# A change to a kernel

A Trainium2 kernel in Tile. Each change is traced through the code before it is run; then its result is given, and at the end why.

## The inputs

From the reference program:

~~~python
D_MODEL = 2048
BATCH = 1
SEQ = 256
DEPTH = 2
CHUNK = 64
N_META = 16
Q_BLOCK = 128
N_MIXERS = 2
RMS_EPS = 1e-6
DA_HEADS = 8
DA_HEAD_DIM = D_MODEL // (2 * DA_HEADS)
DA_V_DIM = 2 * DA_HEAD_DIM
ROPE_THETA = 500000.0
ROPE_DIM = DA_HEAD_DIM // 4
POOL_WINDOWS = (2, 4, 8, 16)
POOL_GROUPS = len(POOL_WINDOWS)
POOL_GROUP_DIM = D_MODEL // POOL_GROUPS
N_ATTN_LAYERS = (DEPTH + 1) // 2
N_POOL_LAYERS = DEPTH // 2
DEPTH_2 = 1
PLE_DIM = 256
NORM_EPS = 1e-6
RW_HEADS = 16
RW_HEAD_DIM = 64
RW_WIDTH = RW_HEADS * RW_HEAD_DIM
RW_DECAY_LORA = 64
RW_A_LORA = 64
RW_GATE_LORA = 160
RW_GN_EPS = 64e-5
RW_COLS = 3 * RW_WIDTH + RW_DECAY_LORA + RW_A_LORA + RW_GATE_LORA
RW_SPLITS = (RW_WIDTH, 2 * RW_WIDTH, 3 * RW_WIDTH, 3 * RW_WIDTH + RW_DECAY_LORA, 3 * RW_WIDTH + RW_DECAY_LORA + RW_A_LORA)
MLA_HEADS = 8
MLA_Q_RANK = 512
MLA_KV_RANK = 512
MLA_NOPE = 128
MLA_ROPE = 64
MLA_V = 128
MLA_COLS = MLA_Q_RANK + MLA_KV_RANK + MLA_ROPE
ROPE_BASE = 10000.0
D_FF = 5632
def setup_inputs(seed=0):
    out = dict(first_inputs(seed))
    for name, value in second_inputs(seed + 1).items():
        if name != "x":
            out[name + "_2"] = value
    return out
def setup_inputs(seed=0):
    import zlib
    import numpy as np
    out = dict(_drawn_inputs(seed))
    spreads = {}
    factors = {'pre_mix_norm_2': 2.904,
     'rw_w2_2': 8.0,
     'rw_k_k_2': 7.636,
     'rw_lnx_w_2': 35.959,
     'rw_lnx_b_2': 36.711,
     'mla_q_norm_2': 8.0,
     'mla_kv_norm_2': 8.0,
     'post_mix_norm_2': 5.35,
     'pre_ffn_norm_2': 4.68,
     'conv_b_2': 4.758,
     'post_ffn_norm_2': 22.845,
     'ple_norm_2': 30.396}
    for name, (base, spread) in spreads.items():
        noise = np.random.default_rng([zlib.crc32(name.encode()), seed]).standard_normal(out[name].shape)
        drawn = base * np.exp(spread * noise) if base else spread * noise
        out[name] = __import__('jax').numpy.asarray(drawn.astype(out[name].dtype))
    for name, factor in factors.items():
        out[name] = (out[name] * factor).astype(out[name].dtype)
    return out
~~~

## The kernel

This version passes the check below. Parts that the changes do not touch are left out, as marked.

~~~python
import heapq
import math
from collections import deque
from contextlib import ExitStack
import numpy as np
import concourse.bass as bass
import concourse.tile as tile
from concourse import mybir
from concourse._compat import with_exitstack
F32 = mybir.dt.float32
F32R = mybir.dt.float32r
I32 = mybir.dt.int32
# ... lines 13 to 18 left out
KT = 16
S = 256
# ... lines 21 to 23 left out
FF = 5632
NF = FF // 128
CB = 8
NCHUNK = 6240 // CB
RC = 32
# ... lines 29 to 33 left out
def vector_table():
    t, n = {}, 0
    for name, cnt in [
        ("pre0", 16), ("pre1", 16), ("post0", 16), ("post1", 16), ("lam", 4), ("subln", 2),
        ("pscale", 16), ("premix", 16), ("mu", 27), ("w0", 8), ("a0", 8), ("kk", 8), ("ka", 8),
        ("rk", 8), ("lnw", 8), ("lnb", 8), ("qn", 4), ("kvn", 4), ("postmix", 16),
# ... lines 40 to 61 left out
class Flow:
# ... lines 63 to 70 left out
    def spawn(self, gen, lane=None, delay=0):
        if lane is None:
            self.push(gen, None, self.now + delay)
            return
        q = self.lanes.setdefault(lane, deque())
        q.append(gen)
        if len(q) == 1:
            self.push(gen, lane, self.now + delay)
    def step(self):
        due, _, gen, lane = heapq.heappop(self.heap)
        self.now = max(self.now, due)
        try:
            n = next(gen)
# ... lines 84 to 91 left out
    def tick(self, n):
        to = self.now + n
        while self.heap and self.heap[0][0] <= to:
            self.step()
        self.now = max(self.now, to)
# ... lines 97 to 105 left out
class Weights:
    def __init__(self, nc, dram, raw, hi, lo, ahead, dma_ahead):
        self.nc, self.dram = nc, dram
        self.praw, self.phi, self.plo = raw, hi, lo
# ... lines 110 to 112 left out
        self.raw, self.hi, self.lo = {}, {}, {}
# ... lines 114 to 120 left out
            t = self.praw.tile([128, CB * 128], F32, tag="raw", name=f"raw{i}")
# ... lines 122 to 124 left out
    def split_to(self, n):
        while self.done < min(n, NCHUNK):
# ... lines 127 to 132 left out
            for i in range(self.parts):
                s = rng(i * w, w)
                self.nc.scalar.activation(hi[:, s], raw[:, s], AF.Copy)
# ... lines 136 to 139 left out
    def next(self, spec):
        i = len(self.plan)
        self.plan.append(spec)
        c, b = divmod(i, CB)
        if b == 0:
            self.hi.pop(c - 1, None)
            self.lo.pop(c - 1, None)
            self.split_to(max(c + self.ahead, c + 1))
            self.load_to(min(c + self.dma_ahead, self.done + 3))
            self.ahead = min(self.ahead + 1, self.most)
        s = rng(b * 128, 128)
        return self.hi[c][:, s], self.lo[c][:, s]
class Acc:
    def __init__(self, ps):
        self.ps = ps
        self.free = False
# ... lines 156 to 158 left out
def trunk_kernel(ctx, tc, out, wdram, vecs, consts, h0, pT, positions, upto=None):
    nc = tc.nc
    ctx.enter_context(tc.manual_schedule())
    def pool(name, bufs=1, space=None, stack=ctx):
# ... lines 163 to 167 left out
    praw = pool("praw", 4)
# ... lines 169 to 176 left out
    W = Weights(nc, wdram, praw, phi, plo, 5, 9)
    F = Flow()
# ... lines 179 to 182 left out
    h = hp.tile([128, KT, L1], F32, name="h")
    nc.sync.dma_start(vec[:, 0:64], vecs[:, 0:64])
    for i in range(8):
        nc.sync.dma_start(h[:, rng(2 * i, 2), :], h0[:, rng(2 * i, 2), :])
        W.load_to(min(i + 1, 4))
        if i == 3:
            nc.sync.dma_start(cst, consts[:, :NCS])
    nc.sync.dma_start(vec[:, 64:], vecs[:, 64:NV])
    def C(name, n):
        return cst[:, rng(CST[name], n)]
    def V(name, i=0, n=1):
        return vec[:, rng(VEC[name] + i, n)]
    ident = C("ident", 128)
    ones = C("ones", 128)
    gX = cp.tile([128, 2, 2, S], F32R, name="gX")
    mhalf = cp.tile([128, 4], F32, name="mhalf")
    nc.gpsimd.memset(mhalf, -0.5)
    warm = cp.tile([128, 4], F32, name="warm")
    nc.scalar.activation(warm, mhalf, AF.Exp)
    over = {}
    for n in (D, 512):
        over[n] = cp.tile([128, 1], F32, name=f"over{n}")
        nc.gpsimd.memset(over[n], 1.0 / n)
    X = xp.tile([128, 2, KT, L1], F32R, name="X")
    ring = deque()
    def acc_tile():
        if len(ring) == 3:
            F.until(lambda: ring[0].free)
            ring.popleft()
        a = Acc(accp.tile([128, 512], F32, tag="acc", name="acc"))
        ring.append(a)
        return a
    def bg_tile(lane=0):
        return bgp[lane].tile([128, 512], F32, tag="bg", name="bg")
    def hi_of(hi, src, scale=1.0):
        nc.scalar.activation(hi, src, AF.Copy, scale=scale)
    def lo_of(lo, src, hi, scale=None):
        if scale is None:
            nc.vector.tensor_tensor(lo, src, hi.bitcast(F32), ALU.subtract)
        else:
            nc.vector.scalar_tensor_tensor(lo, src, scale, hi.bitcast(F32), ALU.mult, ALU.subtract)
    def triple(ps, spec, xh, xl, first, last):
        wh, wl = W.next(spec)
        nc.tensor.matmul(ps, lhsT=wh, rhs=xh, start=first, stop=False)
# ... lines 227 to 237 stand in the diff
            accs = [Acc(bg_tile(i // 2)) for i in range(len(tiles))]
        else:
            accs = [acc_tile() if i < 3 else Acc(bg_tile((i - 3) // 2)) for i in range(len(tiles))]
        ks = len(tiles[0][1])
        if lead:
            W.ahead = 2
        for k in range(lead):
            pre(k)
        for k in range(ks):
            if lead and k < ks - 2:
                W.ahead = 2
            if pre and k + lead < ks:
                pre(k + lead)
# ... lines 251 to 260 stand in the diff
            self.acc = sp.tile([128, L1], F32, tag=name, name=name, bufs=1)
            self.tail = None
            self.n = 0
        def add(self, src, last=False):
            T = self.T
            if self.n == 0:
                nc.scalar.activation(self.acc[:, :T], src, AF.Square)
            else:
                t = sp.tile([128, L1], F32, tag="tmp", name="sq", bufs=4)
                nc.scalar.activation(t[:, :T], src, AF.Square)
                if last:
                    self.tail = t
                else:
                    nc.gpsimd.tensor_tensor(self.acc[:, :T], self.acc[:, :T], t[:, :T], ALU.add)
            self.n += 1
    def rstd(box, sq, D_, eps, name, p=sp, waits=(0, 0, 0)):
        T = sq.T
        n = 68 if T == L1 else 128
        nt = T // n
        st = stp.tile([128, 512], F32, tag="st", name="st")
        for i, src in enumerate((sq.acc, sq.tail)):
            for j in range(nt):
                nc.tensor.matmul(st[:n, rng(i * nt + j, 1)], lhsT=src[:, rng(j * n, n)], rhs=over[D_],
                                 start=True, stop=True)
        yield waits[0]
        m = sp.tile([128, 4], F32, tag="rs_m", name="rs_m")
        nc.vector.tensor_copy(m[:n, :nt], st[:n, :nt])
        nc.vector.scalar_tensor_tensor(m[:n, :nt], st[:n, rng(nt, nt)], eps, m[:n, :nt], ALU.add, ALU.add)
        r = sp.tile([128, 4], F32, tag="rs_r", name="rs_r")
        nc.gpsimd.tensor_tensor(r[:n, :nt], m[:n, :nt], mhalf[:n, :nt], ALU.pow)
        yield waits[1]
        bc = stp.tile([128, 512], F32, tag="st", name="st_b")
        for j in range(nt):
            nc.tensor.matmul(bc[:, rng(j * n, n)], lhsT=r[:n, rng(j, 1)].to_broadcast([n, 128]),
                             rhs=ident[:n, :n], start=True, stop=True)
        yield waits[2]
        rb = p.tile([128, T], F32, tag=name, name=name, bufs=1)
        nc.scalar.activation(rb, bc[:, :T], AF.Copy)
        box.ps = bc[:, :T]
# ... lines 300 to 308 left out
    def break_(sq, px, n, dst):
        b = Box()
        g = rstd(b, sq, D, 1e-6, "rb")
        ps = [bg_tile(1), bg_tile(1)]
        def tile(i):
            for k in range(2):
                triple(ps[i // 2][:, rng(i % 2 * S, S)], wspec("w_ple_2", 4 * n + i)(k),
                       px[:, 0, k, :], px[:, 1, k, :], k == 0, k == 1)
        def out(i):
            t = dst(i)
            nc.scalar.activation(t, ps[i], AF.Copy, scale=0.5)
            for u in range(2) if n < 3 else ():
                nc.sync.dma_start(d_e[4 * n + 2 * i + u], t[:, rng(u * S, S)])
        def last():
# ... lines 323 to 325 left out
        next(g)
        tile(1)
        next(g)
        tile(2)
        out(0)
        next(g)
        tile(3)
        for _ in g:
            pass
        F.spawn(last(), delay=30)
        return b
    def wspec(name, m, cols=None):
        c = rng(m * 128, 128) if cols is None else cols
        return lambda k: (name, rng(k * 128, 128), c)
    def into_x(y, rb, hs, T, gain, sq, res=None, keep=None):
        ts = {}
        def product(k):
            if y is not None and k < KT:
                ts[k] = res.tile([128, T], F32, tag="res", name="res", bufs=3)
                eng, r = (nc.gpsimd, rb.v) if k % 2 else (nc.vector, rb.v if k else rb.ps)
                eng.tensor_tensor(ts[k], y[:, k, :], r, ALU.mult)
        def add(k):
            if k >= KT:
                return
            if y is not None:
                nc.vector.tensor_tensor(hs[:, k, :], hs[:, k, :], ts.pop(k), ALU.add)
            hi_of(X[:, 0, k, :T], hs[:, k, :], V(gain, k) if gain else 1.0)
            if sq is not None:
                sq.add(hs[:, k, :], k == KT - 1)
            if keep is not None and k % 2:
                nc.sync.dma_start(keep[:, rng(k - 1, 2), :], hs[:, rng(k - 1, 2), :])
        def rest(k):
            lo_of(X[:, 1, k, :T], hs[:, k, :], X[:, 0, k, :T], V(gain, k) if gain else None)
        state = [0, 0, 0]
        def run(k):
            if state[0] == 0:
                product(0)
                add(0)
                state[:2] = [1, 1]
            for i, (f, ahead) in enumerate(((product, 3), (add, 1), (rest, 0))):
                while state[i] <= min(k + ahead, KT - 1):
                    f(state[i])
                    state[i] += 1
        return run
# ... lines 370 to 378 stand in the diff
                      bg=group > 3)
        y = room()
        for m in range(KT):
            F.spawn(ev(accs[m] if m < group else mtile(wspec(name, m), xs, T), m))
        F.drain()
        return y, sq
    b1 = ExitStack()
    ao_p = pool("ao_p", 1, None, b1)
    AO = ao_p.tile([128, 2, KT, L1], F32R, name="AO")
    at = ExitStack()
    cons = pool("at_c", 1, None, at)
    ap2 = pool("at_2", 2, None, at)
    sq0 = Squares(L1, "sqacc")
    rb0 = Box()
    rtab = cons.tile([128, 2, L1], F32, name="rtab")
    nc.sync.dma_start(rtab, consts[:, NCS:].rearrange("p (i t) -> p i t", i=2))
    rcos = cons.tile([128, L1], F32, name="rcos")
    rsin = cons.tile([128, L1], F32, name="rsin")
    swp = []
    for i in range(2):
        t = cons.tile([128, L1], F32, name=f"swp{i}")
        nc.gpsimd.memset(t, 0.0)
        swp.append(t)
    swn = [0]
    LAM0 = 0.8 - 0.6 * math.exp(-0.3 * 0)
    nlam = cons.tile([128, 1], F32, name="nlam")
    subc = cons.tile([128, 2], F32, name="subc")
    def lam():
        lp = cons.tile([128, 2], F32, name="lp")
        for i in range(2):
            nc.vector.tensor_tensor(lp[:, rng(i, 1)], V("lam", 2 * i), V("lam", 2 * i + 1), ALU.mult)
        yield 20
        lps = stp.tile([128, 512], F32, tag="st", name="lps")
        nc.tensor.matmul(lps[:, :2], lhsT=ones, rhs=lp, start=True, stop=True)
        yield 20
        le = cons.tile([128, 2], F32, name="le")
        nc.scalar.activation(le, lps[:, :2], AF.Exp)
        nc.vector.tensor_tensor(nlam, le[:, 1:2], le[:, 0:1], ALU.subtract)
        nc.vector.tensor_scalar(nlam, nlam, -LAM0, None, ALU.add)
        nc.vector.tensor_scalar(subc, V("subln", 0, 2), 0.5 * (1.0 - LAM0), None, ALU.mult)
# ... lines 419 to 429 left out
    def attn_head(hd, q, k, v, res):
        vn = ap2.tile([128, 3, 256], F32, tag="vn", name="vn", bufs=1)
        for j, (o, n) in enumerate(KTL):
# ... lines 433 to 435 left out
            nc.scalar.activation(vn[:n, j, :], ps[:n, :256], AF.Copy)
# ... lines 437 to 447 left out
        for i in range(2):
# ... lines 449 to 452 left out
            for j in range(3):
                n = QT[j][1]
                nc.vector.tensor_reduce(mx[:n, rng(j, 1)], s[:n, rng(SO[j], QK[j])], AX.X, ALU.max)
# ... lines 456 to 459 left out
            for j in range(3):
                n = QT[j][1]
                nc.scalar.activation(e[:n, rng(SO[j], QK[j])], s[:n, rng(SO[j], QK[j])], AF.Exp,
                                     bias=mx[:n, rng(j, 1)], scale=SCALE1, accum_out=st[:n, j, rng(i, 1)])
# ... lines 464 to 494 left out
        nc.scalar.activation(aT[:72, 0:256], t1[:72, 0:256], AF.Copy)
        nc.scalar.activation(aT[:, 256:384], t1[:, 256:384], AF.Copy)
# ... lines 497 to 510 left out
        on = ap2.tile([128, 3, 256], F32, tag="on", name="on", bufs=1)
# ... lines 512 to 540 left out
    def aspec(kind, hd, i):
        base = {"q": 0, "k": D, "v": 2 * D, "g": 3 * D}[kind] + hd * 256 + i * 128
        return wspec("attn_w_in", 0, base + PERM_INV if kind in "qk" else rng(base, 128))
# ... lines 544 to 546 left out
    def attn_evict(kind, hd, i, a):
# ... lines 548 to 551 left out
        if kind in "qk":
# ... lines 553 to 559 left out
            a.free = True
            nc.gpsimd.tensor_tensor(z[0:48], z[0:48], w[0:48], ALU.add)
            t[tag] = z
        elif kind == "v":
# ... lines 564 to 566 left out
            a.free = True
            if i == 1:
                yield 24
                F.spawn(attn_head(hd, (t["q0"], t["q1"]), (t["k0"], t["k1"]), t["v"], res), 0)
        else:
            z = ap2.tile([128, L1], F32, tag="gz", name="gz", bufs=1)
            nc.vector.tensor_tensor(z, a.ps[:, :L1], rb0.v, ALU.mult)
            a.free = True
            yield 12
            th = ap2.tile([128, L1], F32, tag="gt", name="gt", bufs=1)
            nc.scalar.activation(th, z, AF.Tanh, scale=0.5)
# ... lines 578 to 596 left out
    def after0():
# ... lines 598 to 601 left out
        F.spawn(lam())
    xs0 = xlist(X, L1)
    G = 6
    pre0 = into_x(None, None, h, L1, "pre0", sq0)
    pre0(0)
    W.split_to(1)
    accs = mgroup([(aspec(*o), xs0, L1) for o in order[:G]], pre0, 2, lambda: F.spawn(after0()))
    for o, a in zip(order, accs):
        F.spawn(attn_evict(*o, a))
    for o in order[G:]:
        F.spawn(attn_evict(*o, mtile(aspec(*o), xs0, L1)))
    px = []
    def room0():
# ... lines 615 to 617 left out
        F.spawn(split_embed(px[0], yp.tile([128, 2, S], F32, name="pf0")))
        return yp.tile([128, KT, L1], F32, name="y")
    y, sq = out_proj("attn_w_out", xlist(AO, L1), L1, room0, "post0", lambda k: k in ao_done, 3)
    rp_ = pool("rp0", 1, None, b1)
    rb = break_(sq, px[0], 0, lambda i: rp_.tile([128, 2 * S], F32, name=f"e0{i}"))
    sq1 = Squares(L1, "sqacc2")
    rb1 = Box()
    xsu = xlist(X, L1)
    xsg = xlist(X, S, NM)
    utiles = [(wspec("pool_w_in", i), xsu, L1) for i in range(16)]
    gtiles = [(wspec("pool_w_in", 16 + i), xsg, S) for i in range(16)]
    accs = mgroup(utiles[:4] + gtiles[:1], into_x(y, rb, h, L1, "pre1", sq1, rp_), 3,
                  lambda: F.spawn(rstd(rb1, sq1, D, 1e-6, "rb2", waits=EASY)))
# ... lines 631 to 634 left out
    PO = po_p.tile([128, 2, KT, S], F32R, name="PO")
# ... lines 636 to 638 left out
    nc.vector.tensor_scalar(psc, V("pscale", 0, 16), 0.5, None, ALU.mult)
    po_done = set()
    def evict_u(a, gi, i, mix):
# ... lines 642 to 645 left out
        a.free = True
# ... lines 647 to 660 left out
    def evict_pg(a, i, sgs):
# ... lines 662 to 664 left out
        a.free = True
        yield 12
        th = pp.tile([128, S], F32, tag="pth", name="pth")
        nc.scalar.activation(th, z, AF.Tanh, scale=0.5)
# ... lines 669 to 672 left out
    def evict_po(a, m, sgs):
        yield 5
        while m % 4 not in sgs:
            yield 4
        t = pp.tile([128, S], F32, tag="pgo", name="pgo")
        nc.vector.scalar_tensor_tensor(t, a.ps[:, :S], psc[:, rng(m, 1)], sgs[m % 4], ALU.mult, ALU.mult)
        a.free = True
        hi_of(PO[:, 0, m, :], t)
        yield 16
        lo_of(PO[:, 1, m, :], t, PO[:, 0, m, :])
        po_done.add(m)
    mixes, gates = {}, {}
    def u_tiles(gi):
        mixes[gi] = pp.tile([128, 2, 4, S], F32R, tag="mix", name="mix")
        for i in range(4):
            m = 4 * gi + i
            a = accs[i] if gi == 0 else mtile(*utiles[m])
            F.spawn(evict_u(a, gi, i, mixes[gi]), 2 if gi == 0 else None)
    def g_tiles(gi):
        gates[gi] = {}
        for i in range(4):
            m = 4 * gi + i
            F.spawn(evict_pg(accs[4 + m] if m < 1 else mtile(*gtiles[m]), i, gates[gi]),
                    3 if gi == 0 else None)
    def o_tiles(gi):
        xm = xlist(mixes.pop(gi), S)
        for i in range(4):
            F.spawn(evict_po(mtile(
                lambda k: ("pool_w_group", rng(gi * 512 + k * 128, 128), rng(i * 128, 128)), xm, S),
                4 * gi + i, gates[gi]))
    u_tiles(0)
    g_tiles(0)
    for gi in range(4):
        if gi < 3:
            u_tiles(gi + 1)
        o_tiles(gi)
        if gi < 3:
            g_tiles(gi + 1)
    def room1():
        pl.close()
        yp = pool("y_p1", 1, None, b1)
# ... lines 714 to 720 stand in the diff
    if upto == "b1":
        into_x(y, rb, hx, S, None, None, rp_)(KT)
        nc.sync.dma_start(out, hx)
        b1.close()
        h_ctx.close()
        return W.plan
    d_h = dp.tile([128, KT, S], F32, name="d_h")
    d_g = dp.tile([32, 128, S], F32, name="d_g")
    d_y = dp.tile([2, 8, 128, S], F32, name="d_y")
    d_b = dp.tile([8, 128, S], F32, name="d_b")
    d_m = dp.tile([2, 64, RC * RC], F32, name="d_m")
# ... lines 732 to 737 stand in the diff
        return wspec("w_in_2", 0, cols)
    t2cols = np.concatenate([np.arange(4384, 4416), np.arange(3328, 3360), np.arange(4416, 4448), -np.ones(32, np.int64)])
    accs = mgroup([(win(c), xs2, S) for c in (rng(3072, 128), rng(3200, 128), t2cols, rng(0, 128),
                                              rng(1024, 128))],
                  into_x(y, rb, hx, S, "premix", sq2, rp_, d_h), 3,
                  lambda: F.spawn(rstd(rb2, sq2, D, 1e-6, "rb2", waits=EASY)))
    F.until(lambda: rb2.v is not None)
    rb2 = rb2.v
    b1.close()
    h_ctx.close()
    b2 = ExitStack()
    bp = pool("bp", 1, None, b2)
    omu = bp.tile([128, 27], F32, name="omu")
    nc.vector.tensor_scalar(omu, V("mu", 0, 27), -1.0, 1.0, ALU.mult, ALU.add)
    hw0 = bp.tile([128, 8], F32, name="hw0")
    nc.gpsimd.tensor_scalar(hw0, V("w0", 0, 8), 0.5, None, ALU.mult)
    ha0 = bp.tile([128, 8], F32, name="ha0")
    nc.gpsimd.tensor_scalar(ha0, V("a0", 0, 8), 0.5, None, ALU.mult)
    nka = bp.tile([128, 8], F32, name="nka")
    nc.gpsimd.tensor_scalar(nka, V("ka", 0, 8), -1.0, None, ALU.mult)
    oka = bp.tile([128, 8], F32, name="oka")
    nc.gpsimd.tensor_scalar(oka, V("ka", 0, 8), -1.0, 1.0, ALU.mult, ALU.add)
    waX = bp.tile([128, 2, 1, S], F32R, name="waX")
    cosT = bp.tile([128, S], F32, name="cosT")
    sinT = bp.tile([128, S], F32, name="sinT")
    kA = bp.tile([128, S], F32, name="kA")
    kB = bp.tile([128, S], F32, name="kB")
    bones = C("bones", 128)
    shp = pool("shp", 1, None, b2)
    def rope_tables(zk):
        rp = sl.tile([128, 4, S], F32, tag="yn", name="rp")
        ang, n, r = (rp[:, i, :] for i in range(1, 4))
        pi = rp[:, 0, :].bitcast(I32)
        nc.sync.dma_start(pi, positions.to_broadcast([128, S]))
        yield 30
        nc.vector.tensor_copy(ang, pi)
        nc.vector.tensor_scalar(ang, ang, C("invf", 1), None, ALU.mult)
        MAGIC = 12582912.0
        for dst, off in ((sinT, 0.0), (cosT, 0.25)):
# ... lines 777 to 802 left out
    def shift(a, mi, dst, t, zb=None):
# ... lines 804 to 807 left out
        a.free = True
        yield 10
        x = t["sp"].tile([128, S], F32, tag="zt", name="zt", bufs=2)
        nc.scalar.activation(x, zb[:, 1:], AF.Copy, scale=omu[:, rng(mi, 1)])
        yield 14
        p, q = zb[:, :S], x
        if len(dst.shape) == 3:
            p, q = cs(p), cs(q)
        nc.vector.scalar_tensor_tensor(dst, p, V("mu", mi), q, ALU.mult, ALU.add)
# ... lines 817 to 819 left out
    def open_scan(b):
        for n, shape in (
            ("ar", [128, 4, NCK, 64]), ("gm", [128, 4, NCK, 64]), ("kb", [128, NCK, 4, 64]),
            ("uv", [128, NCK, 4, 64]), ("pc", [128, 4, NCK]),
        ):
            rec[b][n] = sl.tile(shape, F32, tag=n, name=f"{n}{b}")
# ... lines 826 to 842 left out
    def prelim(p, b, r, k, vt, ca, ta, box):
# ... lines 844 to 847 left out
        def tmp(n, shape=None, bufs=2):
            return sp_.tile(shape or [128, S], F32, tag=n, name=n, bufs=bufs)
        cb, pb = t["cb"], t["pb"][p % 2]
        nc.vector.tensor_scalar(ca[:, :, 16:], ca[:, :, 16:], 1.0, None, ALU.add)
        sq = tmp("sq", bufs=1)
        nc.scalar.activation(sq, k, AF.Square, scale=V("kk", p))
        kk0, b0, k2, rka = (tmp(n) for n in ("kk0", "b0", "k2", "rka"))
        nc.vector.tensor_scalar(kk0, k, V("kk", p), None, ALU.mult)
# ... lines 856 to 858 left out
        nc.vector.tensor_scalar(rkb, bones, V("rk", p), None, ALU.mult)
# ... lines 860 to 869 left out
        ps = bg_tile(1)
        nc.tensor.matmul(ps[:, 0:S], lhsT=rkb, rhs=rka, start=True, stop=True)
        nc.tensor.matmul(ps[0:2, rng(S, S)], lhsT=bones[:, 0:128:64], rhs=sq, start=True, stop=True)
        yield 12
        nc.scalar.activation(pb[:, :, 1:], x[:, :, 16:], AF.Exp, scale=-0.5 * DECAY)
        pinv = cs(tmp("rka"))
        nc.scalar.activation(pinv, x[:, :, 16:], AF.Exp, scale=0.5 * DECAY)
        ss = tmp("sq", bufs=1)[0:2]
        nc.scalar.activation(ss, ps[0:2, rng(S, S)], AF.Copy)
# ... lines 879 to 887 left out
    def gram(p, b, r, vt, box):
# ... lines 889 to 903 left out
        ps = bg_tile()
# ... lines 905 to 922 left out
        for half in range(2):
# ... lines 924 to 929 left out
            nc.scalar.activation(t["kb"][0:64, cc, q, :], pv[0:64, :, 0:64], AF.Copy)
            nc.vector.tensor_copy(t["kb"][64:128, cc, q, :], pv[0:64, :, 64:128])
            nc.scalar.activation(t["uv"][0:32, cc, q, :], pv[64:96, :, 0:64], AF.Copy)
            nc.vector.tensor_copy(t["uv"][64:96, cc, q, :], pv[64:96, :, 64:128])
            yield 8
    def solve(b):
# ... lines 936 to 939 left out
        HR = RC // 2
        m = sl.tile([128, RC, RC], F32, tag="yn", name="m")
        s = sl.tile([128, RC], F32, tag="ssv", name="ssv")
        T = sl.tile([128, HR, RC], F32, tag="tts", name="tts")
        nc.gpsimd.memset(T, 0.0)
# ... lines 945 to 952 left out
        Tf = T.rearrange("p r i -> p (r i)")
# ... lines 954 to 956 left out
        for j in range(RC - 1):
# ... lines 958 to 960 left out
            nc.vector.tensor_tensor(
                xv, m[:, j : j + 1, j + 1 :].to_broadcast([128, n, w]),
                T[:, 0:n, j : j + 1].to_broadcast([128, n, w]), ALU.mult)
            nc.vector.tensor_tensor(T[:, 0:n, j + 1 :], T[:, 0:n, j + 1 :], xv, ALU.add)
# ... lines 965 to 967 left out
        for h in range(2):
            nc.sync.dma_start(d_t[b].rearrange("m (r h i) -> h m r i", h=2, i=RC)[h], T[rng(h * 64, 64)])
# ... lines 970 to 977 left out
    def chain(b):
# ... lines 979 to 984 left out
        for c in range(NCK):
# ... lines 986 to 1009 left out
            nc.scalar.activation(uv[32:64, c], us[32:64], AF.Copy)
# ... lines 1011 to 1021 left out
                St = sl.tile([128, 4, 64], F32, tag="S", name="S", bufs=2)
# ... lines 1023 to 1032 left out
    def post(b, lane):
# ... lines 1034 to 1040 left out
        nc.vector.tensor_reduce(mean, yn, AX.X, ALU.add)
# ... lines 1042 to 1048 left out
        nc.vector.tensor_reduce(var, sqt, AX.X, ALU.add)
# ... lines 1050 to 1055 left out
        for q in range(4):
# ... lines 1057 to 1065 left out
            nc.vector.tensor_scalar(yo, ps[:, :S], V("lnw", p), V("lnb", p), ALU.mult, ALU.add)
# ... lines 1067 to 1073 left out
    def pair_in(p, b, begun=()):
# ... lines 1075 to 1082 left out
        def ev_tanh(a, dst, view, bias):
            yield 5
            nc.scalar.activation(dst, view(a.ps[:, :S]), AF.Tanh, bias=bias, scale=0.5)
            a.free = True
# ... lines 1087 to 1096 left out
        def tile(i, mi, dst):
            a = begun[i] if i < len(begun) else mtile(win(rng(i * 1024 + p * 128, 128)), xs2, S)
            F.spawn(ev(a, mi + p, dst), delay=28 if i < len(begun) and i else 0)
        def lora(name, rows, dst, *args):
            fill_until(lambda: rec["wa"])
            a = mtile(lambda k: (name, rows, rng(p * 128, 128)), xlist(waX, S), S)
            F.spawn(ev_tanh(a, dst, *args))
# ... lines 1104 to 1118 left out
        F.spawn(prelim(p, b, r, k, vt, ca, ta_, box), 5)
        F.spawn(run(), 0)
    def gate(i):
        def ev(a):
# ... lines 1123 to 1125 left out
            a.free = True
            yield 12
            nc.scalar.activation(z, z, AF.Tanh, scale=0.5)
            yield 16
            nc.sync.dma_start(d_g[i], z)
        F.spawn(ev(mtile(win(rng(4448 + i * 128, 128)), xs2, S)))
# ... lines 1132 to 1138 left out
    W.parts, W.share = 2, 4
# ... lines 1140 to 1143 left out
    def first_tiles(i, a):
# ... lines 1145 to 1150 left out
        if i == 0:
            nc.scalar.activation(z[0:64], z[0:64], AF.Tanh)
# ... lines 1153 to 1157 left out
        else:
            nc.scalar.activation(z, z, AF.Tanh, scale=0.5)
# ... lines 1160 to 1167 left out
    for i in range(3):
        F.spawn(first_tiles(i, accs[i]))
    for p in range(4):
        pair_in(p, 0, accs[3:5] if p == 0 else ())
    def scan(b):
# ... lines 1173 to 1175 left out
        F.spawn(post(b, 1 - b), 5 if b == 0 else 0)
    F.spawn(scan(0), 0)
# ... lines 1178 to 1181 left out
    F.spawn(scan(1), 0)
    if upto == "scan":
# ... lines 1184 to 1187 left out
        return W.plan
# ... lines 1189 to 1193 left out
    def ev_c(a, t, i, gn, sq, j):
# ... lines 1195 to 1197 left out
        a.free = True
        yield 12
        hi_of(t[:, 0, i, :], z, V(gn, i))
        sq.add(z, i == 3)
        yield 16
        lo_of(t[:, 1, i, :], z, t[:, 0, i, :], V(gn, i))
        if i == 3:
            yield 10
            for _ in rstd(rbl[j], sq, 512, 1e-6, f"rbl{j}", ml, EASY):
                yield _
    for j, (c0, gn) in enumerate(((3360, "qn"), (3872, "kvn"))):
        t = ml.tile([128, 2, 4, S], F32R, name=f"cX{j}")
        cX.append(t)
        sq = Squares(S, ("sqacc", "sqacc2")[j])
        for i in range(4):
            F.spawn(ev_c(mtile(win(rng(c0 + i * 128, 128)), xs2, S), t, i, gn, sq, j))
    xq, xkv = xlist(cX[0], S), xlist(cX[1], S)
    SCALE2 = 192 ** -0.5
    begun = {-1}
    def mla_heads(j, q, pe, k, v):
        two = range(2)
        part = ((0, 0, 128), (128, 128, 256))
        ps = [bg_tile(1) for i in two]
# ... lines 1221 to 1229 left out
        for i in two:
            nc.vector.memset(ps[i][0:64, rng(64, 64)], NEG)
            nc.vector.memset(ps[i][0:64, rng(128 + 192, 64)], NEG)
            for u, (o, _, n) in enumerate(part):
                nc.vector.tensor_reduce(st[:, i, rng(u, 1)], ps[i][:, rng(o, n)], AX.X, ALU.max)
        nc.vector.tensor_scalar(st[:, :, 0:2], st[:, :, 0:2], -SCALE2, None, ALU.mult)
        yield 16
        for i in two:
            for u, (o, _, n) in enumerate(part):
                nc.scalar.activation(e[:, i, rng(o, n)], ps[i][:, rng(o, n)], AF.Exp, bias=st[:, i, rng(u, 1)],
                                     scale=SCALE2, accum_out=st[:, i, rng(2 + u, 1)])
# ... lines 1241 to 1253 left out
        nc.scalar.activation(vn, pv, AF.Copy)
# ... lines 1255 to 1261 left out
        nc.scalar.activation(pT[:, 0, :], pt[0][:, :384], AF.Copy)
# ... lines 1263 to 1278 left out
    def mla_pair(j):
        def ev(a, box, tag, rb):
# ... lines 1281 to 1285 left out
            a.free = True
            box.v = t
        def ev_pe(a, box):
# ... lines 1289 to 1294 left out
            a.free = True
# ... lines 1296 to 1301 left out
        def start(bs):
# ... lines 1303 to 1306 left out
            F.spawn(mla_heads(j, v[1::3], v[0], v[2::3], v[3::3]), 1)
# ... lines 1308 to 1312 left out
        F.spawn(ev_pe(mtile(wspec("mla_w_q_up_2", 0, pcols), xq, S), bs[0]))
        for i, hd in enumerate(hds):
            for n, (name, c0, rb) in enumerate((("mla_w_q_up_2", hd * 192, rbl[0]), ("mla_w_kv_up_2", hd * 256, rbl[1]),
                                                ("mla_w_kv_up_2", hd * 256 + 128, rbl[1]))):
                F.spawn(ev(mtile(wspec(name, 0, rng(c0, 128)), (xq, xkv, xkv)[n], S), bs[1 + 3 * i + n],
                           f"m{'qkv'[n]}{i}", rb))
        F.spawn(start(bs))
# ... lines 1320 to 1324 left out
    W.parts, W.share = 1, 0
# ... lines 1326 to 1328 left out
    h = pool("hp2").tile([128, KT, S], F32, name="h2")
    br_ctx = ExitStack()
    br = pool("br", 1, None, br_ctx)
    yF = []
    for i in range(2):
        t = br.tile([128, 8, S], F32, tag=f"yF{i}", name=f"yF{i}")
# ... lines 1335 to 1338 left out
    def load_gate(i):
        t = br.tile([128, S], F32, tag="gt", name="gt", bufs=8)
        nc.gpsimd.dma_start(t, d_g[i])
        gts[i] = t
    for i in range(8):
        load_gate(i)
    def ev_gate(a, i):
        yield 5
        z = br.tile([128, S], F32, tag=f"lg{i}", name="lg")
        nc.vector.tensor_tensor(z, a.ps[:, :S], rb2, ALU.mult)
        a.free = True
        yield 14
        nc.scalar.activation(z, z, AF.Tanh, scale=0.5)
        gts[i] = z
    for i in gates:
        F.spawn(ev_gate(mtile(win(rng(4448 + i * 128, 128)), xs2, S), i))
    yX = [br.tile([128, 2, 8, S], F32R, tag=f"yX{i}", name=f"yX{i}") for i in range(2)]
    mA = br.tile([128, KT, S], F32, name="mA")
    xg = xlist(gX, S)
    GB = np.concatenate([-np.ones(32, np.int64), np.arange(128, 160), -np.ones(64, np.int64)])
    y_done = set()
    def ev_yg(a, p):
        yield 5
        t = br.tile([128, S], F32, tag="yg", name="yg", bufs=4)
        nc.vector.tensor_tensor(t, a.ps[:, :S], yF[0][:, p, :], ALU.mult)
        a.free = True
        hi_of(yX[0][:, 0, p, :], t)
        yield 14
        lo_of(yX[0][:, 1, p, :], t, yX[0][:, 0, p, :])
        y_done.add(p)
    for p in range(8):
        cc = rng(p * 128, 128)
        F.spawn(ev_yg(mtile(lambda k: ("rw_g2_2", rng(0, 128) if k == 0 else GB, cc), xg, S), p))
    def split_mla():
        for p in range(8):
            hi_of(yX[1][:, 0, p, :], yF[1][:, p, :])
            yield 16
            lo_of(yX[1][:, 1, p, :], yF[1][:, p, :], yX[1][:, 0, p, :])
    F.spawn(split_mla(), delay=30)
    for i in range(4):
        nc.gpsimd.dma_start(h[:, rng(4 * i, 4), :], d_h[:, rng(4 * i, 4), :])
# ... lines 1380 to 1393 stand in the diff
        nc.gpsimd.tensor_tensor(t, t, mA[:, m, :], ALU.add)
        yield 12
        hi_of(X[:, 0, m, :S], t, 0.5)
        yield 16
# ... lines 1398 to 1404 stand in the diff
        for m in range(KT):
            a = accs[m] if j == 0 and m < 4 else mtile(wspec(name, m), xb, S)
            F.spawn(ev_br(a, j, m, gts.pop(j * KT + m)))
    def room2():
# ... lines 1409 to 1415 stand in the diff
        into_x(y, rb, h, S, None, None, rp_)(KT)
        nc.sync.dma_start(out, h)
        br_ctx.close()
        return W.plan
    sq3 = Squares(S, "sqacc2")
# ... lines 1421 to 1427 stand in the diff
    F.until(lambda: rb3.v is not None)
    rb3 = rb3.v
    br_ctx.close()
    ff = ExitStack()
    fy = pool("fy", 1, None, ff)
    y = fy.tile([128, KT, S], F32, name="y3")
    f2 = ExitStack()
    fp = pool("fp", 1, None, f2)
    HF = NF // 2
    fX = fp.tile([128, 2, HF, S], F32R, name="fX")
    px.append(fy.tile([128, 2, 2, S], F32R, name="px3"))
    F.spawn(split_embed(px[3], fp.tile([128, 2, S], F32, name="pf3")), delay=40)
    xbs = []
    for i in range(4):
        xb = fp.tile([128, S + 2], F32, name=f"xb{i}")
        nc.gpsimd.memset(xb[:, 0:2], 0.0)
        xbs.append(xb)
    SG = math.sqrt(2.0 / math.pi)
    gated, fdone = {}, set()
    cvec = fp.tile([128, 4 * 88], F32, name="cvec")
    nc.sync.dma_start(cvec, vecs[:, NV:])
    def ev_up(a, j, half):
# ... lines 1450 to 1458 stand in the diff
        nc.vector.scalar_tensor_tensor(t, xb[:, 1 : S + 1], cvec[:, rng(88 + m, 1)], t, ALU.mult, ALU.add)
        nc.vector.scalar_tensor_tensor(t, xb[:, 0:S], cvec[:, rng(m, 1)], t, ALU.mult, ALU.add)
        yield 4
        if half == 0:
            u = fp.tile([128, S], F32, tag="fu", name="fu", bufs=3)
            nc.scalar.activation(u, t, AF.Square)
            yield 12
            nc.vector.tensor_scalar(u, u, 0.044715 * SG, SG, ALU.mult, ALU.add)
            yield 3
            nc.gpsimd.tensor_tensor(u, u, t, ALU.mult)
            yield 12
            nc.scalar.activation(u, u, AF.Tanh)
            yield 12
            nc.vector.scalar_tensor_tensor(u, u, 1.0, t, ALU.add, ALU.mult)
            yield 4
            gated[j] = u
            return
        while j not in gated:
            yield 3
        nc.gpsimd.tensor_tensor(t, t, gated.pop(j), ALU.mult)
        yield 10
        jj = j % HF
        hi_of(fX[:, 0, jj, :], t, 0.5)
# ... lines 1482 to 1499 stand in the diff
        nc.scalar.activation(y[:, m, :], y[:, m, :], AF.Copy, scale=V("postffn", m))
    for half in range(2):
        for j in range(half * HF, (half + 1) * HF):
            for v in range(2):
                i = 2 * j + v
                if i < G:
                    F.spawn(ev_up(accs[i], j, v), delay=14 * i)
                else:
                    F.spawn(ev_up(mtile(*ups[i]), j, v))
        def dspec(m):
            return lambda k: ("w_down_2", rng((half * HF + k) * 128, 128), rng(m * 128, 128))
        accs2 = mgroup([(dspec(m), xf, S) for m in range(4)], lambda k: F.until(lambda: half * HF + k in fdone),
                       bg=True)
        for m in range(KT):
            F.spawn(ev_down(accs2[m] if m < 4 else mtile(dspec(m), xf, S), m, half))
    F.drain()
    f2.close()
    ep = pool("ep", 1, None, ff)
    ep2 = pool("ep2", 1, None, ff)
    e = ep.tile([128, KT, S], F32, name="e")
    rb = break_(sq, px[3], 3, lambda i: e[:, rng(12 + 2 * i, 2), :].rearrange("p m t -> p (m t)"))
    for m in range(0, 12, 4):
        nc.sync.dma_start(e[:, rng(m, 4), :], d_e[rng(m, 4)].rearrange("m p t -> p m t"))
    y4 = ep.tile([128, KT, S], F32, name="y4")
    sq = Squares(S, "sqacc")
    def ev_p(a, m):
# ... lines 1526 to 1543 stand in the diff
        pass
    rb = b.v.rearrange("p (o t) -> p o t", o=1)
    for i in range(8):
        k = rng(2 * i, 2)
        eng = nc.gpsimd if i in (2, 5) else nc.vector
        eng.tensor_tensor(y4[:, k, :], y4[:, k, :], rb.to_broadcast([128, 2, S]), ALU.mult)
        eng.tensor_tensor(h[:, k, :], h[:, k, :], y4[:, k, :], ALU.add)
        nc.sync.dma_start(out[:, k, :], h[:, k, :])
    ff.close()
    return W.plan
PERM_INV = np.empty(128, np.int64)
PERM_INV[0:16] = np.arange(16)
PERM_INV[32:48] = np.arange(16, 32)
PERM_INV[16:32] = np.arange(32, 48)
PERM_INV[48:128] = np.arange(48, 128)
def constants():
    c = np.zeros((128, NC_), np.float32)
    def put(name, a):
        c[: a.shape[0], CST[name] : CST[name] + a.shape[1]] = a
    put("ident", np.eye(128, dtype=np.float32))
    put("ones", np.ones((128, 128), np.float32))
    pos = np.arange(L1, dtype=np.float32)
    inv = np.float32(500000.0) ** (-np.arange(0, 32, 2, dtype=np.float32) / np.float32(32))
    ang = pos[None, :] * inv[:, None].astype(np.float32)
    cos, sin = np.cos(ang).astype(np.float32), np.sin(ang).astype(np.float32)
    cc = np.ones((128, L1), np.float32)
    cc[0:16] = cos
    cc[32:48] = cos
    put("cos", cc)
    ss = np.zeros((64, L1), np.float32)
    ss[0:16] = sin
    ss[32:48] = -sin
    put("sin", ss)
    j = np.arange(128)[:, None] % 32
    i = np.arange(64)[None, :] % 32
    strict = np.arange(64)[None, :] < 32
    put("gmask", np.where(strict, j < i, j <= i).astype(np.float32))
    b = np.zeros((128, 128), np.float32)
    b[:64, :64] = 1
# ... lines 1583 to 1588 left out
def pack_weights(plan, w, out):
    flat = out.reshape(NCHUNK, 128, CB, 128)
    for i, (name, rows, cols) in enumerate(plan):
# ... lines 1592 to 1595 left out
        elif isinstance(cols, np.ndarray):
            flat[c, :, b, cols >= 0] = a[rows][:, cols[cols >= 0]].T
        else:
            flat[c, :, b, :] = a[rows, cols]
def columns(v):
    return np.ascontiguousarray(v.reshape(-1, 128).T)
def pack_vectors(x):
    v = np.zeros((128, NVA), np.float32)
    def put(name, a, i=0):
        v[: a.shape[0], VEC[name] + i : VEC[name] + i + a.shape[1]] = a
# ... lines 1606 to 1618 left out
    for n, k in (("w0", "rw_w0_2"), ("a0", "rw_a0_2"), ("kk", "rw_k_k_2"), ("ka", "rw_k_a_2"),
                 ("rk", "rw_r_k_2"), ("lnw", "rw_lnx_w_2"), ("lnb", "rw_lnx_b_2"),
                 ("qn", "mla_q_norm_2"), ("kvn", "mla_kv_norm_2"), ("postmix", "post_mix_norm_2"),
# ... lines 1622 to 1627 left out
def host_inputs(x):
    tok = np.concatenate([x["meta_tokens"], x["x"][0]], axis=0)
    pt = x["p_2"][0, 0]
    return {
        "vecs": pack_vectors(x),
        "consts": constants(),
        "h0": np.ascontiguousarray(tok.reshape(L1, KT, 128).transpose(2, 1, 0)),
# ... lines 1635 to 1637 left out
def kernel(**inputs):
# ... lines 1639 to 1645 left out
    aps = {
        n: nc.dram_tensor(n, a.shape, mybir.dt.from_np(a.dtype), kind="ExternalInput").ap()
        for n, a in arrays.items()
    }
    out = nc.dram_tensor("out", (128, KT, S), F32, kind="ExternalOutput").ap()
    with _tile.TileContext(nc) as tc:
        plan = trunk_kernel(tc, out, aps["w"], aps["vecs"], aps["consts"], aps["h0"], aps["pT"], aps["pos"])
    mats = {k: v.reshape(-1, v.shape[-1]) for k, v in x.items() if v.ndim > 2}
# ... lines 1654 to 1657 left out
~~~

## The check

Each version is built for the chip and then run in the instruction-level simulator with its race detector on. The run must end, and the outputs must be finite and agree with the reference within bounds. A version can fail by a data race, a semaphore race, a deadlock, NaN or inf, wrong values, a read of memory that it has not written, or a refusal by the build. The simulator fills memory that was never written with NaN and refuses most reads of bytes that still belong to an earlier tile. Tile gives a tile its slot at its first write; tiles of one tag take their slots in the order in which the code first writes them, while other ready work may be reordered; a deadlock over slots is found when the kernel is built.

## Change 1, to the kernel above

~~~diff
--- before.py
+++ after.py
@@ -227,11 +227,26 @@
         nc.tensor.matmul(ps, lhsT=wh, rhs=xl, start=False, stop=False)
         nc.tensor.matmul(ps, lhsT=wl, rhs=xh, start=False, stop=last)
         F.tick(3)
+    def double(ps, spec, pair, xh, first, last):
+        wh, wl = W.next(spec)
+        ps2 = ps.rearrange("p (i t) -> p i t", i=2)
+        if first:
+            nc.tensor.matmul(ps2, lhsT=wh, rhs=pair, start=True, stop=False)
+            nc.tensor.matmul(ps2[:, 0, :], lhsT=wl, rhs=xh, start=False, stop=False)
+        else:
+            nc.tensor.matmul(ps2[:, 0, :], lhsT=wl, rhs=xh, start=False, stop=False)
+            nc.tensor.matmul(ps2, lhsT=wh, rhs=pair, start=False, stop=last)
+        F.tick(3)
+    def product(a, spec, x, n, first, last):
+        if len(x) == 3:
+            double(a.ps, spec, x[2], x[0], first, last)
+        else:
+            triple(a.ps[:, :n], spec, x[0], x[1], first, last)
     def mtile(spec, xs, n):
         a = acc_tile()
         ks = len(xs)
         for k in range(ks):
-            triple(a.ps[:, :n], spec(k), xs[k][0], xs[k][1], k == 0, k == ks - 1)
+            product(a, spec(k), xs[k], n, k == 0, k == ks - 1)
         return a
     def mgroup(tiles, pre=None, lead=0, then=None, bg=False):
         if bg:
@@ -251,10 +266,17 @@
                 if then and k + lead == ks - 1:
                     then()
             for a, (spec, xs, n) in zip(accs, tiles):
-                triple(a.ps[:, :n], spec(k), xs[k][0], xs[k][1], k == 0, k == ks - 1)
+                product(a, spec(k), xs[k], n, k == 0, k == ks - 1)
         return accs
     def xlist(t, n, o=0):
         return [(t[:, 0, k, rng(o, n)], t[:, 1, k, rng(o, n)]) for k in range(t.shape[2])]
+    def xpair(t):
+        return [(t[:, 0, k, :S], t[:, 1, k, :S], t[:, :, k, :S]) for k in range(t.shape[2])]
+    def lower(t, a):
+        nc.scalar.activation(t, a.ps[:, S:], AF.Copy)
+    def whole(t, a):
+        nc.vector.tensor_tensor(t, t, a.ps[:, :S], ALU.add)
+        a.free = True
     class Squares:
         def __init__(self, T, name):
             self.T = T
@@ -370,9 +392,18 @@
     def out_proj(name, xs, T, room, gain, ready, group):
         sq = Squares(T, "sqacc")
         def ev(a, m):
-            if m < KT - 1:
+            last = m == KT - 1
+            if not last:
                 yield 5
-            sq.add(a.ps[:, :T], m == KT - 1)
+            if T == S:
+                lower(y[:, m, :], a)
+                yield 0 if last else 7
+                whole(y[:, m, :], a)
+                yield 0 if last else 7
+                sq.add(y[:, m, :], last)
+                nc.scalar.activation(y[:, m, :], y[:, m, :], AF.Copy, scale=V(gain, m))
+                return
+            sq.add(a.ps[:, :T], last)
             nc.scalar.activation(y[:, m, :], a.ps[:, :T], AF.Copy, scale=V(gain, m))
             a.free = True
         accs = mgroup([(wspec(name, m), xs, T) for m in range(group)], lambda k: F.until(lambda: ready(k)),
@@ -714,7 +745,7 @@
         px.append(yp.tile([128, 2, 2, S], F32R, name="px1"))
         F.spawn(split_embed(px[1], yp.tile([128, 2, S], F32, name="pf1")))
         return yp.tile([128, KT, S], F32, name="y1")
-    y, sq = out_proj("pool_w_out", xlist(PO, S), S, room1, "post1", lambda k: k in po_done, 4)
+    y, sq = out_proj("pool_w_out", xpair(PO), S, room1, "post1", lambda k: k in po_done, 4)
     rp_ = pool("rp1", 1, None, b1)
     rb = break_(sq, px[1], 1, lambda i: rp_.tile([128, 2 * S], F32, name=f"e1{i}"))
     hx = h[:, :, NM:]
@@ -732,6 +763,7 @@
     d_t = dp.tile([2, 64, RC * RC], F32, name="d_t")
     d_s = dp.tile([2, 64, RC], F32, name="d_s")
     xs2 = xlist(X, S)
+    xw2 = xpair(X)
     sq2 = Squares(S, "sqacc2")
     rb2 = Box()
     def win(cols):
@@ -1380,14 +1412,15 @@
     mixed = set()
     def ev_br(a, j, m, g):
         yield 5
+        t = br.tile([128, S], F32, tag="yg", name="mt", bufs=4) if j else mA[:, m, :]
+        lower(t, a)
+        yield 7
+        whole(t, a)
+        yield 2
+        nc.vector.scalar_tensor_tensor(t, g, 1.0, t, ALU.add, ALU.mult)
         if j == 0:
-            nc.vector.scalar_tensor_tensor(mA[:, m, :], g, 1.0, a.ps[:, :S], ALU.add, ALU.mult)
-            a.free = True
             load_gate(m + 8)
             return
-        t = br.tile([128, S], F32, tag="yg", name="mt", bufs=4)
-        nc.vector.scalar_tensor_tensor(t, g, 1.0, a.ps[:, :S], ALU.add, ALU.mult)
-        a.free = True
         if KT + m + 8 < 32 - len(gates):
             load_gate(KT + m + 8)
         yield 18
@@ -1398,7 +1431,7 @@
         lo_of(X[:, 1, m, :S], t, X[:, 0, m, :S], 0.5)
         mixed.add(m)
     for j, name in enumerate(("w_branch_rw_2", "w_branch_mla_2")):
-        xb = xlist(yX[j], S)
+        xb = xpair(yX[j])
         if j == 0:
             accs = mgroup([(wspec(name, m), xb, S) for m in range(4)], lambda k: F.until(lambda: k in y_done),
                           bg=True)
@@ -1409,7 +1442,7 @@
         px.append(br.tile([128, 2, 2, S], F32R, tag="yF0", name="px2"))
         F.spawn(split_embed(px[2], br.tile([128, 2, S], F32, tag="yF1", name="pf2")))
         return mA
-    y, sq = out_proj("w_out_2", xs2, S, room2, "postmix", lambda k: k in mixed, 4)
+    y, sq = out_proj("w_out_2", xw2, S, room2, "postmix", lambda k: k in mixed, 4)
     rp_ = pool("rp2", 1, None, br_ctx)
     rb = break_(sq, px[2], 2, lambda i: br.tile([128, 2 * S], F32, tag=f"e2{i}", name="e2"))
     if upto == "mix":
@@ -1421,7 +1454,7 @@
     rb3 = Box()
     def up_spec(j, half):
         return wspec("w_up_2", half * NF + j)
-    ups = [(up_spec(j, v), xs2, S) for j in range(NF) for v in range(2)]
+    ups = [(up_spec(j, v), xw2, S) for j in range(NF) for v in range(2)]
     G = 5
     accs = mgroup(ups[:G], into_x(y, rb, h, S, "preffn", sq3, rp_), 3,
                   lambda: F.spawn(rstd(rb3, sq3, D, 1e-6, "rb2", waits=EASY)))
@@ -1450,9 +1483,12 @@
         m = half * NF + j
         yield 5
         xb = xbs[(2 * j + half) % 4]
-        nc.vector.tensor_tensor(xb[:, 2:], a.ps[:, :S], rb3, ALU.mult)
-        a.free = True
+        lower(xb[:, 2:], a)
+        yield 7
+        whole(xb[:, 2:], a)
         yield 5
+        nc.gpsimd.tensor_tensor(xb[:, 2:], xb[:, 2:], rb3, ALU.mult)
+        yield 12
         t = fp.tile([128, S], F32, tag=f"ft{half}", name=f"ft{half}", bufs=3)
         nc.scalar.activation(t, xb[:, 2:], AF.Identity, bias=cvec[:, rng(264 + m, 1)], scale=cvec[:, rng(176 + m, 1)])
         yield 12
@@ -1482,18 +1518,19 @@
         yield 10
         lo_of(fX[:, 1, jj, :], t, fX[:, 0, jj, :], 0.5)
         fdone.add(j)
-    xf = xlist(fX, S)
+    xf = xpair(fX)
     sq = Squares(S, "sqacc")
     def ev_down(a, m, half):
         if half == 0:
             yield 5
-            nc.scalar.activation(y[:, m, :], a.ps[:, :S], AF.Copy)
-            a.free = True
+            lower(y[:, m, :], a)
+            yield 7
+            whole(y[:, m, :], a)
             return
         if m < KT - 1:
             yield 5
-        nc.vector.tensor_tensor(y[:, m, :], y[:, m, :], a.ps[:, :S], ALU.add)
-        a.free = True
+        nc.vector.tensor_tensor(y[:, m, :], y[:, m, :], a.ps[:, S:], ALU.add)
+        whole(y[:, m, :], a)
         if m < KT - 1:
             yield 4
         sq.add(y[:, m, :], m == KT - 1)
@@ -1526,18 +1563,21 @@
         last = m == KT - 1
         if not last:
             yield 5
-        t = ep.tile([128, S], F32, tag="et", name="et", bufs=2)
-        nc.scalar.activation(t, a.ps[:, :S], AF.Tanh, scale=0.5)
-        a.free = True
+        t = ep.tile([128, S], F32, tag="et", name="et", bufs=5)
+        lower(t, a)
+        yield 0 if last else 7
+        whole(t, a)
+        yield 0 if last else 7
+        nc.scalar.activation(t, t, AF.Tanh, scale=0.5)
         yield 0 if last else 10
         nc.vector.scalar_tensor_tensor(y4[:, m, :], t, 1.0, e[:, m, :], ALU.add, ALU.mult)
         yield 0 if last else 4
         sq.add(y4[:, m, :], last)
         nc.scalar.activation(y4[:, m, :], y4[:, m, :], AF.Copy, scale=V("plen", m))
-    accs = mgroup([(wspec("w_ple_gate_2", m), xs2, S) for m in range(5)],
+    accs = mgroup([(wspec("w_ple_gate_2", m), xw2, S) for m in range(5)],
                   into_x(y, rb, h, S, None, None, ep2), 3)
     for m in range(KT):
-        F.spawn(ev_p(accs[m] if m < 5 else mtile(wspec("w_ple_gate_2", m), xs2, S), m))
+        F.spawn(ev_p(accs[m] if m < 5 else mtile(wspec("w_ple_gate_2", m), xw2, S), m))
     F.drain()
     b = Box()
     for _ in rstd(b, sq, D, 1e-6, "rb"):
~~~

### Trace

1. Hunks in order.
 - `double`, `product`, `mtile`: new two-wide product into the whole [128,512] accumulator (one 2 KiB bank).
 - `mgroup`, `xpair`, `lower`, `whole`: `mgroup` calls `product`; 3-tuples of operands; evictions of the upper and lower 256 columns.
 - `out_proj`: for T == S, eviction into `y[:, m, :]`, then squares, then gain.
 - `pool_w_out` uses `xpair(PO)`; `xw2 = xpair(X)`.
 - `ev_br`: writes `mA[:, m, :]` or a tile of tag "yg" (4 bufs) by two steps; `xb = xpair(yX[j])`.
 - `w_out_2` and `ups` use `xw2`.
 - `ev_up`: `xbs` written in three steps, one on gpsimd.
 - `xf = xpair(fX)`; `ev_down` adds both halves.
 - `ev_p`: tag "et" from 2 to 5 bufs, three steps; operands `xw2`.

2. Arithmetic of `double`. With first true, `matmul(ps2, lhsT=wh, rhs=pair, start=True...)` writes columns 0..255 with wh·xh and 256..511 with wh·xl. Then `matmul(ps2[:, 0, :], lhsT=wl, rhs=xh, start=False...)` adds wl·xh to the lower columns. For later k both matmuls have `start=False`, the narrow one first and the wide one last. The Trainium skill's PSUM page says that a `first_mm` matmul clears the bits of the whole bank and sets them on its own output columns. The wide first matmul covers all 512, so does any later one meet a clear bit? No: every later column adds. The sum lower + upper is the old three-product sum. At k = ks-1 the wide matmul carries `stop=last`, covering the entire started region. No shown list has ks = 1 with a 3-tuple (16, 8 or 22).

3. Operand shapes. `t[:, :, k, :S]` on X [128,2,16,L1] gives [128,2,256]; likewise PO, yX [128,2,8,S] and fX [128,2,22,S]. `ps2` is [128,2,256], 512 fp32 elements, exactly one bank, within the moving limit of 512. The partition dimension stays first. `rearrange` on a tile is already used in `Tf = T.rearrange(...)`. Legal.

4. Which evictions see a split accumulator? Lists turned to `xpair`: pool out, both branches, `w_out_2`, `ups`, `xf`, ple gate. Their consumers are `out_proj.ev`, `ev_br`, `ev_up`, `ev_down`, `ev_p`; each reads both halves. The first `out_proj` has T = L1 and `xlist(AO, L1)`, a 2-tuple, and takes the old path. `xs2` remains an `xlist` for `win(...)` and for the gates, which read only `:S`. `break_` calls `triple` directly. `into_x` defines its own local `product(k)`; `mtile` and `mgroup` stand outside it and bind the new one. No reader is left with half a sum.

5. Engine legality. `lower` is an ACT copy from fp32 PSUM to SBUF. `whole` is `tensor_tensor(t, t, a.ps[:, :S])`, one PSUM input, allowed for VectorE. The half-1 `ev_down` does two such adds. `nc.gpsimd.tensor_tensor(xb[:, 2:], xb[:, 2:], rb3, ...)` needs `rb3` in SBUF. The assignment to `box.v` falls in omitted lines, but `into_x` gives `rb.v` to gpsimd on odd k, and `rstd` keeps PSUM apart as `box.ps`; `rb3 = rb3.v` is the SBUF form.

6. `out_proj` for T == S. Spawned at time 0: `lower` at 5, `whole` at 12, squares and gain at 19. The gain writes `y[:, m, :]` in place after the Square read it, both on ACT over a tracked tile. m = 15 uses zero yields; could its square precede m = 14's? m = 14 was spawned 16·3 = 48 ticks earlier and needs 19. The tail is a separate tile in any case, and `F.drain()` precedes `break_`. For `w_out_2`, y is `mA`: does `lower` overwrite `mA` before `ev_br` reads it? The group waits on `k in mixed` for all 16, and `mixed.add(m)` follows the gpsimd add of `mA[:, m, :]`. Closed.

7. Accumulator release. `a.free` now comes at 12 rather than 5. `acc_tile` does `F.until(lambda: ring[0].free)`, which steps the pending generators, and none of those waits for a new acc tile before freeing. The bg tiles: `mgroup` with 5 tiles takes lane 0 twice; the next bg user after `ups` is `accs2`, dozens of tiles later. After `out_proj`, a drain stands before `break_` takes `bg_tile(1)` twice. Could ACT's read of an old bg tile be queued behind a matmul that waits for it? No, the eviction is emitted first.

8. Tag "yg" in `ev_br`, j = 1. ACT writes t at 5 and reads it again in `hi_of`, so too many live tiles could form an ACT cycle. Last read: 5+7+2+18+12+16 = 60 after spawn. Each tile has ks = 8, so spawns are 24 apart. Tile 0 is live 5..60; tile 1 writes at 29, tile 2 at 53, tile 3 at 77, tile 4 (which needs slot 0) at 101. 101 > 60. At the start, leftovers of `ev_yg` were consumed before `k in y_done` let branch 0 run. Four slots suffice.

9. Gate loads. `load_gate(m + 8)` still follows the `scalar_tensor_tensor` that reads g, so the tag "gt" with 8 bufs is not asked for a slot whose reader lies behind. Does `gts.pop(j * KT + m)` find its key? Key 8 is loaded at 14 after the spawn of m = 0 and popped after the tiles 4 to 8 were emitted, 5·24 = 120 ticks. Key 16 comes from m = 8, popped 8 tiles on. Key 24 comes from j = 1, m = 0, again 8 tiles before use, or from `gates`. In time.

10. `xbs` in `ev_up`. These four buffers are not rotated by the pool; the emission order carries the meaning. From the start of a generator: `lower` 5, `whole` 12, gpsimd 17, Identity 29, taps 41. Reuse is by tile i+4. The first five get delays 14·i: i = 4 writes `xbs[0]` at 56+5 = 61, after i = 0 read it at 41. i = 5 begins once acc 0 is free (12), then 48 ticks of matmuls: write near 65 on `xbs[1]`, whose taps were at 14+41 = 55. Middle: i = 20 writes 192 ticks after i = 16. The last, i = 87, is the same. The margin holds; `xb[:, 0:2]` keeps its zeros because all new writes start at column 2.

11. Tags "ft0"/"ft1", 3 bufs. For ft0, i = 0 writes at 29 and is last read by the final multiply at 41+4+12+3+12+12 = 84. The fourth user, i = 6, spawns near 108 and writes near 137. ft1 has users i = 1, 3, 5, then 7 at about 185; i = 1 waits for `gated[0]` at about 88 and finishes by about 115. No ACT cycle.

12. `ev_down`. Half 0: `lower` writes y[:, m], `whole` completes it: upper + lower. Half 1 adds upper, then lower. Half 0's last eviction is long past when half 1's down tiles run, after 44 up tiles. `fX` is overwritten in half 1 after the half-0 down matmuls were emitted; the dependency is tracked.

13. Tag "et". The first five `ev_p` spawn together: at 5 all five `lower` calls enter the ACT queue, while each tanh on ACT comes at 19. With fewer than five slots the ACT queue would wait on its own later tanh. `bufs=5` fits exactly five. m = 5 writes after acc 0 is free (12), 48 ticks and 5 more, about 65; tile 0 is last read at 29. For m = 15 the zero yields start 48 ticks after m = 14, whose square comes at 33. Space: +3 KiB in `ep`; e 16, y4 16, et 5, and res 3 in ep2 make 40 KiB, less than the closed `fX` alone at 44 KiB. Closed.

14. Ordering of X. The wide matmul at k needs X's lo half. `rest(k)` has run by `pre(k + lead)`, which the old triple needed too. The weight plan still gets one `W.next` per (tile, k), so packing agrees.

15. Weighing. No fault came out. The riskiest new access is the burst of five `lower(t, a)` into tag "et" ahead of their tanh on the same engine, closed by `bufs=5`; next is the reuse of `xbs[0]` at 61 against the taps at 41. The remaining risk is a name or timing line in the omitted parts. The forecast is that the version ends and agrees with the reference.

Verdict before the run: it passes the check (chance of passing: 86 in 100).

### Result

The version passed the check.

## Why change 1 passed

A near version deadlocked:

~~~text
DeadlockException: Deadlock detected!
Tile raw763_27199 (needed by I-27200, InstDMACopy from kernel.py::122) is waiting for a slot of tag 'raw' of pool 'praw' (bufs=4); all of that tag's slots are held by raw759_27114, raw760_27137, raw761_27159, raw762_27197.
Tile et_27181 (needed by I-27182, InstActivation from kernel.py::276) is waiting for a slot of tag 'et' (without tag= or offset=, a tile's tag is its name) of pool 'ep' (bufs=2); all of that tag's slots are held by et_27177, et_27179.
If the tiles on a line above must be live at the same time, raise bufs= for their tag or give some of them another tag.
  line 1691, in kernel: with _tile.TileContext(nc) as tc:
~~~

From that version to this one:

~~~diff
--- before.py
+++ after.py
@@ -1564,5 +1564,5 @@
         if not last:
             yield 5
-        t = ep.tile([128, S], F32, tag="et", name="et", bufs=2)
+        t = ep.tile([128, S], F32, tag="et", name="et", bufs=5)
         lower(t, a)
         yield 0 if last else 7
~~~

The place most likely to break is the start of the gate phase of `ev_p`. The five accumulators of `mgroup` are finished together, so after `yield 5` five `lower(t, a)` calls enter the ACT queue in a row. The `AF.Tanh` of the first tile, also on ACT, is emitted only at tick 19. A tile is released by the later `scalar_tensor_tensor` into `y4`, which needs that Tanh. Five first writes therefore need five slots, and `bufs=5` gives them. By tile 5, at about tick 65, tile 0 was last read at tick 29.

The near version differs only in `bufs=2`. Its message shows `et_27177` and `et_27179` holding both slots while `et_27181` waits at an InstActivation, the third `lower`. ACT is in order, so the Tanh that would free a slot stands behind the waiting copy. The `raw` line is likely the same stop seen from the weights: the `AF.Copy` splits that free raw tiles queue on ACT too.

Before the change two slots sufficed, because one ACT Tanh made the tile and only VectorE read it afterwards. The rule comes from the message and the code, where `tc.manual_schedule()` makes ACT keep the written order.

On a chip. No chip run of this version is shown, and a pass in the simulator leaves that open.

The trace in hindsight. Step 13 decided it: five copies ahead of the first tanh, closed by `bufs=5`, and the near run confirms that two are too few. Four slots failing is not run.

Step 7 is false in "`a.free` now comes at 12 rather than 5": in half 1 of `ev_down`, `whole` still runs at 5, and at once for m = 15; in `out_proj` and `ev_p` the last tile has zero yields. The earlier release only helps, so its conclusion stands.

The tick, slot and byte sums of steps 8 to 13 recount correctly. Step 5 rested partly on the left-out lines that set `box.v`, and step 7 on the unprinted `until`. The pass settles both doubts for the simulator.

To carry over. When, under `tc.manual_schedule()`, an eviction gains a second instruction on the same engine, with the tile's release depending on it, count how many first writes of that tag are emitted before the first such later instruction and compare that with `bufs`.
